# A change to a kernel

A Trainium2 kernel in raw Bass. Each change is traced through the code before it is run; then its result is given, and at the end why.

## The inputs

From the reference program:

~~~python
D_MODEL = 1024
BATCH = 1
SEQ = 256
DEPTH = 2
DEC_BATCH = 8
DEC_SEQ = 4
PAST_LEN = 1024
PAGE_SIZE = 128
HEAD_DIM = 64
ROT_DIM = HEAD_DIM // 4
ROPE_THETA = 500000.0
NORM_EPS = 1e-6
SCALE = HEAD_DIM ** -0.5
NEG_INF = -1e30
TINY = 1e-30
FORCE = 1e9
DIL_PATTERNS = ((128, 1), (512, 4), (2048, 16))
N_DIL = len(DIL_PATTERNS)
A_HEADS = 8
A_KV = 2
A_REP = A_HEADS // A_KV
A_WIDTH = A_HEADS * HEAD_DIM
A_QBLOCK = 128
B_WIDTH = D_MODEL // 2
CONV_W = 3
C_HEADS = 8
C_KV = 2
C_REP = C_HEADS // C_KV
C_WIDTH = C_HEADS * HEAD_DIM
CMP_LEN = 32
CMP_STRIDE = 16
CMP_HIDDEN = 2 * HEAD_DIM
SLC_BLOCK = 64
SLC_TOP = 16
WIN_C = 512
BAND = 128
C_QBLOCK = 64
N_NSA_ROWS = 4
N_BRANCH = 3
IN_NAMES = tuple(n for n, _ in IN_SPLITS)
IN_OFFSETS = tuple(int(v) for v in np.cumsum([w for _, w in IN_SPLITS])[:-1])
N_IN = sum(w for _, w in IN_SPLITS)
kernel_name = 'hybrid_dilated_conv_nsa_decoder_step'
~~~

The reference program's inputs, by name, type and shape:

~~~text
x_prompt: float32 [1, 256, 1024]
x_sample: float32 [8, 4, 1024]
cache_dil1_kv: float32 [2, 8, 128, 2, 2, 64]
cache_dil4_kv: float32 [2, 8, 512, 2, 2, 64]
cache_dil16_kv: float32 [2, 8, 1024, 2, 2, 64]
cache_win_kv: float32 [2, 8, 512, 2, 2, 64]
state_conv: float32 [2, 8, 2, 512]
cache_nsa_kv: float32 [2, 80, 128, 4, 2, 64]
page_table: int32 [8, 8]
norm_g: float32 [2, 1024]
w_in: float32 [2, 1024, 9752]
conv_w: float32 [2, 3, 512]
cmp_pe_k: float32 [2, 32, 64]
cmp_pe_v: float32 [2, 32, 64]
cmp_wk1: float32 [2, 2048, 128]
cmp_wk2: float32 [2, 128, 64]
cmp_wv1: float32 [2, 2048, 128]
cmp_wv2: float32 [2, 128, 64]
w_up_a: float32 [2, 512, 1024]
w_up_b: float32 [2, 512, 1024]
w_up_c: float32 [2, 512, 1024]
w_out: float32 [2, 1024, 1024]
final_norm_g: float32 [1024]
~~~

## The kernel

This version passes the check below. Parts that the changes do not touch are left out, as marked.

~~~python
import concourse.bass as bass
from concourse import mybir
import collections
import itertools
import numpy as np
FP32 = mybir.dt.float32
BF16 = mybir.dt.bfloat16
I32 = mybir.dt.int32
R32 = mybir.dt.float32r
ALU = mybir.AluOpType
ACT = mybir.ActivationFunctionType
AX = mybir.AxisListType
P = 128
D_MODEL = 1024
KT = D_MODEL // P
DEPTH = 2
SEQ = 256
REQ = 8
NEW = 4
NS = REQ * NEW
T = SEQ + NS
PROMPT_STORES = 3
POOL_PAGES = 15
POOL_PAGES_FIRST = 8
NEW_STORES = 3
PAST = 1024
PAGE = 128
PAGES = PAST // PAGE
HD = 64
HALF_ROT = 8
THETA = 500000.0
KV = 2
REP = 4
HEADS = KV * REP
EPS = 1e-6
NEG = -1e30
SCALE = HD ** -0.5
WIDTH = 512
WT = WIDTH // P
CMP_LEN, CMP_STRIDE, SLC = 32, 16, 64
NCP = (SEQ - CMP_LEN) // CMP_STRIDE + 1
NROW = (SEQ // 2 + 16) // 8
POS_ROW = SEQ // 2 // 8
NCS = (PAST - CMP_LEN) // CMP_STRIDE + 1
NBLK = PAST // SLC
NPH = (REQ * PAGES * 5) // 4
D1, D4, D16, WIN = 128, 512, 1024, 512
K16 = D16 // 16 * NEW
HB = 2
RB = REQ // HB
PARTS = (P, P, NS)
TOK0 = (0, P, 2 * P)
G_TOK = 7
KEYED = ("d1", "d4", "d16", "win", "slc")
NK = len(KEYED)
VW = NK * P
VCOL = {n: P * i for i, n in enumerate(KEYED)}
A_TYPES = ("d1", "d4", "d16")
FILLS_BANK = (("A", 0, REP - 1), ("A", 1, REP - 1), ("C", 1, REP - 1))
TILES = [("k", t) for t in KEYED] + [("cmp", 0), ("cmp", 1)] + [("q", t, r) for t in range(4) for r in range(REP)] + \
        [("v", t) for t in KEYED]
V_SLC = TILES.index(("v", "slc"))
V_FIRST, K_SLC = TILES.index(("v", "d1")), TILES.index(("k", "slc"))
RAW_AFTER = {("q", 2, 0): ("k", 0, 1), ("q", 3, 0): ("q", 0, 1), ("v", "d1"): ("q", 1, 1), ("v", "slc"): ("k", 1, 0)}
ROPE_AT = {4: ("k", 0, 0), 5: ("k", 1, 0), 7: ("k", 0, 1)} | {9 + 4 * t + 2 * h: ("q", t, h) for t in range(4) for h in range(2)}
NORM_AT = {10 + 2 * i: i for i in range(KT)}
MIX = P + K16 + 3 * NS
S_MIX, S_WIN = D4, D4 + MIX
S_WNEW = S_WIN + WIN
S_SNEW = S_WNEW + NS
S_SLC = S_SNEW + NS
S_CMP = S_SLC + PAST
S_ALL = S_CMP + 64
MASK_COLS = dict(a=3 * 256, c=256, cmp0=256, cmp1=256, sd4=D4, smix0=MIX, smix1=MIX, swin=WIN,
                 smisc0=P, smisc1=P)
def mask_at():
    at, out = 0, {}
    for name, n in MASK_COLS.items():
        out[name] = (at, at + n)
        at += n
    return out, at
class Now:
    layer = 0
def of_layer(key, layer):
    return (Now.layer if layer is None else layer, key)
class Signal:
    def __init__(self, nc, name, keys, by=1):
        self.sem, self.by, self.name = nc.alloc_semaphore(name), by, name
        self.place = {k: i + 1 for i, k in enumerate(keys)}
        assert len(self.place) == len(keys), name
        self.raised = 0
    def inc(self, key, layer=None):
        self.raised += 1
        assert self.place[of_layer(key, layer)] == self.raised, (self.name, key)
        return self.sem, self.by
    def at(self, key, layer=None):
        return self.sem, self.by * self.place[of_layer(key, layer)]
class Ring:
    def __init__(self, nc, name, keys, n, by=1, parts=lambda key: 1, free=True, first=0, given=(), restart=False,
# ... lines 100 to 102 left out
        self.full = [nc.alloc_semaphore(f"{name}{b}_full") for b in range(n)]
        self.free = [nc.alloc_semaphore(f"{name}{b}_free") for b in range(n)] if free else None
        self.released = set()
        self.slot, self.nth, self.fills, self.last = {}, {}, {}, {}
# ... lines 107 to 115 left out
    def buf(self, key, layer=None):
        return self.slot[of_layer(key, layer)]
    def fill(self, key, layer=None):
        return self.full[self.buf(key, layer)], self.by
    def is_full(self, key, layer=None):
        return self.full[self.buf(key, layer)], self.by * self.fills[of_layer(key, layer)]
    def release(self, key):
        k = of_layer(key, None)
        assert k not in self.released, k
        self.released.add(k)
        return self.free[self.slot[k]], 1
    def is_free(self, key):
        return self.free[self.buf(key)], self.nth[of_layer(key, None)] - 1
    def is_used(self, key, layer=None):
        return self.free[self.buf(key, layer)], self.nth[of_layer(key, layer)]
    def before(self, key):
        return self.last[of_layer(key, None)]
def wait(eng, sem_value):
    if sem_value[1] > 0:
        eng.wait_ge(*sem_value)
def prompt_units():
    return [(br, qt, r) for br in "AC" for qt in range(2) for r in range(REP)]
FEATS = [("za", kt) for kt in range(WT)] + [("zc", kt) for kt in range(WT)] + \
        [(kind, kt) for kt in range(WT) for kind in ("h", "c", "b", "zb")]
def unit_types(u):
    br, qt, _ = u
    if br == "C":
        return [("slc", "win")]
    return [A_TYPES] if qt == 0 else [A_TYPES[0:2], A_TYPES[2:3]]
def unit_chunks(u):
    return [(t, kb) for types in unit_types(u) for t in types for kb in range(u[1] + 1)]
def unit_turns(u):
    pieces = [(i, g) for i in range(len(unit_chunks(u))) for g in range(KV)]
    return [pieces[j:j + 4] for j in range(0, len(pieces), 4)]
def turns_in(u, part):
    n = len(unit_turns(u))
    return range(min(n, 2)) if part == 0 else range(2, n)
def steps(layer):
    out = []
    def splits(item, *quarters):
        return [(kind, item, q) for q in quarters for kind in ("round", "split")]
    def of_tile(kind, n):
        return (kind, ("tok", n // 4) if n < len(TILES) else ("feat", 0), n % 4)
    def tile_splits(*places):
        return [of_tile(kind, n) for n in places for kind in ("round", "split")]
# ... lines 161 to 186 left out
    def next_feat():
        n = len(FEATS) - len(feats)
        return [("feat",) + feats.pop(0)] + ([("pages", 0)] if n == 20 else [("pages", 1), ("pages", 2)] if n == 23 else [])
    coming = {kind: iter(range(4, len(FEATS))) for kind in ("round", "split")}
    def ahead(kind):
        return [(kind, ("feat", n // 4), n % 4) for n in itertools.islice(coming[kind], 1)]
    tail = lambda i: [("pturn", units[i], 1)] if i >= 0 and len(unit_turns(units[i])) > 2 else []
    pieces = [(hb, kind, bp, lh) for hb in range(HB) for kind in range(2) for bp in range(2) for lh in range(2)]
    begun = iter(pieces)
    begin = lambda: [(kind,) + z for z in itertools.islice(begun, 1) for kind in ("pround", "psplit")]
    w1_split = lambda kind, part: [("wround", kind, part), ("wsplit", kind, part)]
    blocks = {(0, 1): [("gates",)], (4, 1): [("vstack",)], (10, 0): [("ghid",)],
              (11, 0): [("ghidt",)], (12, 0): [("gkc",)], (13, 0): [("cscore", 0)], (14, 0): [("cturn", 0)],
              (14, 1): [("cpv", 0), ("gateC", 0)], (15, 0): [("cscore", 1)] + begin(), (15, 1): begin()}
    for i, u in enumerate(units):
        out.append(("score", u, 0))
        if i == 0:
            out.append(("gct",))
        second = (lambda kind: ahead(kind)) if i % 2 else (lambda kind: [])
        out += tail(i - 2) if u[0] == "C" else []
        out += ahead("round") + ([("gkcr",)] if i == 13 else []) + ahead("split") +             {13: w1_split(0, 0), 15: w1_split(0, 1)}.get(i, [])
        if len(unit_types(u)) == 2:
            out += next_feat() + tail(i - 2) + second("round") + [("score", u, 1)] + second("split") + late
        else:
            out += [("exp", u)] + next_feat() + (tail(i - 2) if u[0] == "A" else []) + second("round") + late + \
                [("scale", u)] + second("split")
        late = []
        if i >= 2:
            out.append(("pv", units[i - 2]))
            if units[i - 2][0] == "A" and units[i - 2][2] == REP - 1:
                late = [("gateA", units[i - 2][1])]
        if len(unit_types(u)) == 2:
            out.append(("exp", u))
        out += blocks.get((i, 0), [])
        if i >= 1:
            out.append(("pturn", units[i - 1], 0))
        if i % 2:
            out += next_feat()
        if len(unit_types(u)) == 2:
            out.append(("scale", u))
        out += blocks.get((i, 1), [])
    done = iter(pieces)
    def piece(*between):
        z = next(done)
        ends = z[3] and z[0:3] != (1, 1, 1)
        return [("hid",) + z, *between] + [("hpost",) + z[0:3]] * ends + begin() + [("htail",) + z[0:3]] * ends
    out += [("sscore", 0, "d4"), ("pv", units[-2])] + piece() + w1_split(1, 0) + \
           [("sscore", 0, "mix"), ("cturn", 1), ("pturn", units[-1], 0), ("sexp", 0, "A")] + piece() + \
           [("cpv", 1), ("pv", units[-1]), ("gateC", 1)] + w1_split(1, 1) + \
           [("sscore", 0, "win"), ("sscore", 0, "new")] + piece() + \
           [("sturn", 0, "d4")] + piece() + \
           [("spv", 0, "d4"), ("sturn", 0, "mix"), ("sexp", 0, "win")] + piece() + \
           [("spv", 0, "mix"), ("sturn", 0, "anew"), ("kc", 0)] + \
           piece(("spv", 0, "anew"), ("soA", 0)) + piece(("sscore", 0, "cmp"), ("sexp", 0, "cmp")) + \
           [("sgateA", 0), ("sscore", 1, "d4")] + piece(("cmpt", 0), ("sscore", 1, "mix"), ("sturn", 0, "win")) + \
           [("sexp", 1, "A")] + piece() + \
           [("vc", 0), ("spv", 0, "win"), ("sturn", 1, "d4")] + piece() + \
           [("spv", 1, "d4"), ("sturn", 1, "mix"), ("imp", 0)] + piece() + \
           [("impsum", 0), ("spv", 1, "mix"), ("sturn", 1, "anew")] + \
           piece(("spv", 1, "anew"), ("soA", 1)) + piece() + [("kc", 1)] + \
           piece(("sgateA", 1), ("sscore", 1, "win")) + piece() + \
           [("sscore", 1, "cmp"), ("sexp", 1, "cmp"), ("sscore", 0, "slc0"), ("sscore", 0, "slc1"), ("sexp", 0, "slc")] + piece()
    out += [("cmpt", 1), ("sturn", 0, "cnew"), ("sscore", 1, "new"), ("hpost", 1, 1, 1), ("htail", 1, 1, 1), ("sturn", 0, "slc0"), ("sexp", 1, "win"),
            ("imp", 1), ("spv", 0, "cnew"), ("sturn", 0, "slc1"), ("vc", 1), ("impsum", 1)] + splits(("gate", 0, 0), 0) + \
           [("sscore", 1, "slc0"), ("sscore", 1, "slc1")] + splits(("gate", 0, 0), 1) + [("sturn", 1, "win"), ("sexp", 1, "slc")] + \
           [("gate", 0, 0, 0), ("spv", 1, "win")] + splits(("gate", 0, 0), 2) + \
           [("gate", 0, 0, 1), ("spv", 0, "slc0"), ("spv", 0, "slc1"), ("sturn", 1, "cnew"), ("soC", 0)] + splits(("gate", 0, 0), 3) + \
           [("sturn", 1, "slc0"), ("spv", 1, "cnew"), ("gate", 0, 0, 2), ("sturn", 1, "slc1"), ("sgateC", 0),
            ("osplit", 0), ("spv", 1, "slc0")] + splits(("up", 0, 0), 0, 1) + \
           [("gate", 0, 0, 3), ("spv", 1, "slc1")] + splits(("up", 0, 0), 2, 3) + splits(("gate", 0, 1), 0) + \
           [("up", 0, 0, 0)] + splits(("gate", 0, 1), 1) + [("up", 0, 0, 1), ("up", 0, 0, 2)] + \
           splits(("up", 0, 1), 0) + [("up", 0, 0, 3), ("osplit", 1)] + splits(("up", 0, 1), 1)
    items = [(fh, i) for fh in range(2) for i in range(3)]
    for j, (fh, i) in enumerate(items):
        if j == 0:
            continue
        for q in range(4):
            out += [("gate", fh, i, q)]
            ahead, q2 = divmod(4 * j + q + 2, 4)
            if ahead < 6:
                out += splits(("gate",) + items[ahead], q2)
            out += [("up", fh, i, q)]
            if ahead == 6:
                out += splits(("down", 0), 2 * q2, 2 * q2 + 1)
            if q < 2 and j == 1:
                out += [("soC", 1)] if q == 0 else [("sgateC", 1), ("osplit", 2)]
            if ahead < 6:
                out += splits(("up",) + items[ahead], q2)
    return [(layer, s) for s in out]
def start(layer, i):
    return [(layer, ("start", i))] + [(layer, ("square", i))] * (layer > 0)
def program_steps():
    halves = lambda layer, q: [(layer, (kind, ("tok", 0), q)) for kind in ("round", "split")]
# ... lines 280 to 291 left out
def trunk_program(nc, a, o):
    ALL = program_steps()
    STEPS = [s for layer, s in ALL if layer == 0]
    LAYERS = range(DEPTH)
    UNITS = prompt_units()
    MASK, NMASK = mask_at()
    SBUF_BASE = -(-nc.sbuf_base // 32) * 32
    of = lambda *kinds: [s for s in STEPS if s[0] in kinds]
# ... lines 300 to 302 left out
    def sb(name, shape, dt=FP32):
        place[name] = row_end[0]
        n = int(np.prod(shape[1:])) * (2 if dt == BF16 else 4)
        row_end[0] += -(-n // 32) * 32
        return nc.alloc_sbuf_tensor_at(name, shape, dt, offset=SBUF_BASE + place[name])
    def rounded(name, shape, tail="_r"):
        return nc.alloc_sbuf_tensor_at(name + tail, shape, R32, offset=SBUF_BASE + place[name])
    x = sb("x", [P, KT, T])
    gT = sb("gT", [P, DEPTH + 1, KT])
# ... lines 312 to 340 left out
    old = kvp[:, 0:3072]
    hid = [old[:, 512 * i:512 * (i + 1)] for i in range(2)]
    hidp, hidt = old[:, 1024:1280], old[:, 1280:1536]
    by_kind = lambda z: z.rearrange("p (k g n) -> p k g n", k=2, g=KV)
# ... lines 345 to 361 left out
    ROWS = NROW - 1
# ... lines 363 to 367 left out
    PT = sb("PT", [P, 2, 768])
# ... lines 369 to 408 left out
    def col(at, n=1):
        return small[:, at:at + n]
# ... lines 411 to 424 left out
    ps = [nc.alloc_psum_tensor(f"bank{i}", [P, 512], FP32) for i in range(8)]
    pj_keys = []
    tr_keys, sc_keys, o_keys, pt_keys = [], [], [], []
    in_turn_bank = lambda s: s[0] == "kc" or s == ("impsum", 0)
    for layer, s in ALL:
        k = s[0]
        if k in ("proj", "gc", "feat", "gkc", "kc", "vc", "gate", "up", "down", "imp", "impsum") and not in_turn_bank(s):
            pj_keys.append((layer, s))
        if k in ("gates", "ghid"):
            pj_keys.append((layer, s))
        if k == "hid" and s[4] == 0:
            pj_keys.append((layer, s[0:4]))
        if in_turn_bank(s) or k in ("root", "rnt", "spread", "vturn", "gct", "ghidt", "cturn", "cmpt", "sturn", "sgateA", "sgateC"):
# ... lines 438 to 444 left out
        if k == "pv" and s[1][2] == 0:
            o_keys.append((layer, ("o",) + s[1][0:2]))
        if k == "spv" and s[2] == "d4":
            o_keys.append((layer, ("o", "s", s[1])))
        if k == "sturn":
            pt_keys.append((layer, s))
    PJ = Ring(nc, "proj_bank", pj_keys, 2)
    TR = Ring(nc, "turn_bank", tr_keys, 2)
    SC = Ring(nc, "score_bank", sc_keys, 2)
    O = Ring(nc, "out_bank", o_keys, 2)
    PTR = Ring(nc, "probT", pt_keys, 3, free=False)
# ... lines 456 to 467 left out
    BIG = Ring(nc, "big", layered(big_keys), 3, by=16, free=False, first=2, given=[(0, ("tok", 0))], restart=True)
    gate_keys = [("gate", fh, i) for fh in range(2) for i in range(3)] + [("down", nh) for nh in range(2)]
    up_keys = [("up", fh, i) for fh in range(2) for i in range(3)]
    GW = Ring(nc, "gate_weights", layered(gate_keys), 2, by=16, parts=lambda key: key != gate_keys[0], free=False, restart=True)
    UW = Ring(nc, "up_weights", layered(up_keys), 2, by=16, free=False, restart=True)
# ... lines 473 to 477 left out
    def ring_of(k):
        return GW if k in gate_keys else UW if k in up_keys else BIG
    plain = big
    def bigb(k, big=big):
        if k in up_keys:
            return big[2][:, 2048 * UW.buf(k):2048 * (UW.buf(k) + 1)]
        if k == gate_keys[0]:
            return (paged if big is plain else paged_r)[1][:, :]
        return big[ring_of(k).buf(k)][:, :]
    def low(k):
        return bigb(k, big_r)
    def halves_of(k):
        return {(2, UW.buf(k, 0))} if k in up_keys else set() if k == gate_keys[0] else {(ring_of(k).buf(k, 0), h) for h in range(2)}
    def place_used_by(layer, k):
        sooner = [(z, j) for z in range(layer + 1) for j in (loads if z < layer else loads[0:loads.index(k)])]
        latest = {half: [z for z in sooner if half in halves_of(z[1])][-1:] for half in halves_of(k)}
        return sorted({z[0] for z in latest.values() if z}, key=sooner.index)
    split_keys = [k for k in big_keys if k[0] in ("tok", "feat")]
    def high_buf(k):
        return (gate_keys if k in gate_keys else split_keys).index(k) % 2
    def high(k):
        if k in up_keys:
            return kvp_r[:, 1 - UW.buf(k), :]
        return paged_r[high_buf(k)][:, :]
    FIRST_GATE = [qTC_high[:, :], kvp_r[:, 1, 0:1024], kvp_r[:, 0, 0:1024], kvp_r[:, 0, 1024:2048]]
    def high_part(k, q):
        return FIRST_GATE[q] if k == gate_keys[0] else split_part(high(k), k, q)
    def split_part(z, k, q):
        n = z.shape[1] // 4
        return z[:, n * q:n * (q + 1)]
    def high_used_by(layer, k):
        for keys in (gate_keys, up_keys, split_keys):
            if k in keys and keys.index(k) >= 2:
                return layer, keys[keys.index(k) - 2]
        if k in split_keys and layer:
            return layer - 1, gate_keys[-2 + high_buf(k)]
        return None
    both = lambda *key: [key + (h,) for h in range(2)]
    page_keys = sum([both("cmp", which, hb) for hb in range(HB) for which in range(2)], []) + both("slc", 0, 1) + \
        both("slc", 0, 0) + [("slc", 1, 1, 0)] + both("slc", 1, 0) + [("slc", 1, 1, 1)]
    PAGE_PLACES = [paged[0], paged[1], big[0], long]
    PAGE_SLOTS = {("cmp", 0, 0): 1, ("cmp", 1, 0): 0, ("cmp", 0, 1): 1, ("cmp", 1, 1): 0, ("slc", 0, 1): 2,
                  ("slc", 0, 0): 1, ("slc", 1, 0): 0, ("slc", 1, 1): 3}
    HALF = RB * PAGES // 2
    def page_share(key, z):
        n = POOL_PAGES_FIRST if key[0:3] == ("cmp", 0, 0) else POOL_PAGES
        return [i for i in range(HALF * key[3], HALF * (key[3] + 1)) if (i % 2 == 0 and i < 2 * n) == (z == 0)]
    PG = [Ring(nc, f"pages_{who}", layered(page_keys), 8, by=16, parts=lambda key, z=z: len(page_share(key, z)),
               free=False, slots=lambda key: 2 * PAGE_SLOTS[key[0:3]] + key[3])
          for z, who in enumerate(("pool", "sp"))]
    def page_parts(piece):
        hb, kind, bp, lh = piece
        low = piece_rows(paged_r[PAGE_SLOTS[("cmp", kind, hb)]], piece)
        high = page_high[PIECES.index(piece) % 2].rearrange("p (m n) -> p m n", m=16)
        return [z.rearrange("p m (l n) -> p m l n", l=4) for z in (high, low)]
    def piece_rows(z, piece):
        _, _, bp, lh = piece
        rows = z[:, 2048 * bp:2048 * (bp + 1)].rearrange("p (m n) -> p m n", m=16)
        return rows[:, :, 64 * lh:64 * (lh + 1)]
    def piece_high(piece):
        return page_high[PIECES.index(piece) % 2].rearrange("p (m n) -> p m n", m=16)
    def pgb(key):
        return PAGE_PLACES[PAGE_SLOTS[key[0:3]]][:, :].rearrange("p (b g n) -> p b g n", b=RB, g=PAGES)
# ... lines 541 to 544 left out
    x_split = Signal(nc, "x_split", [z for z in all_of("start") if z[0] < DEPTH])
# ... lines 546 to 554 left out
    ROPED = [s[1:] for s in of("rope")]
# ... lines 556 to 565 left out
    HIDDEN = [s[0:4] for s in of("ghidt", "hid") if s[0] == "ghidt" or s[4] == 1]
    PIECES = [s[1:] for s in of("hid")]
# ... lines 568 to 583 left out
    dchain = nc.alloc_semaphore("dve_link")
    stored, stored_new = nc.alloc_semaphore("prompt_stored"), nc.alloc_semaphore("new_stored")
    copied = nc.alloc_semaphore("caches_copied")
    x_in = [nc.alloc_semaphore(f"x{i}_in") for i in range(KT // 2)]
    first_of_all_in, first_rounded, first_split = (nc.alloc_semaphore("first_half_" + z) for z in ("in", "rounded", "split"))
    first_in = [nc.alloc_semaphore(f"first_weights{q}_in") for q in range(4)]
    g_in, const_in, late_in = [nc.alloc_semaphore(n) for n in ("norm_g_in", "constants_in", "late_constants_in")]
    v_stacked = Signal(nc, "new_values_stacked", [(z, "all") for z in LAYERS])
    FIRST = gate_keys[0]
    first_half_in = [nc.alloc_semaphore(f"half_{i}_of_first_gate_in") for i in range(2)]
    x_kept = nc.dram_tensor("x_kept", [P, KT, T], FP32).ap()
    x_stored, x_back = nc.alloc_semaphore("x_stored"), nc.alloc_semaphore("x_back")
    set_up, y_ready, y_out = [nc.alloc_semaphore(n) for n in ("set_up", "y_ready", "y_out")]
    tanhs = [s for s in STEPS if s[0] == "gate" or (s[0] == "feat" and s[1][0] == "z")]
    tanh_slot = {s: i % 4 for i, s in enumerate(tanhs)}
    def tanh_free(s):
        i = tanhs.index(s)
        if i < 4:
            return None
        before = tanhs[i - 4]
        return PJ.is_used(before if before[0] == "feat" else ("up",) + before[1:])
    def pt_full(key):
        return TR.is_used(key + (len(unit_turns(key[1])) - 1,) if key[0] == "pturn" else key)
    def unit_used(u):
        return O.is_full(("o",) + u[0:2]) if u in FILLS_BANK else pv_done.at(("pv", u))
    def pt_used(layer, key):
        if key[2] == "slc1":
            return O.is_full(("o", "s", key[1]), layer)
        return pv_done.at(("spv",) + key[1:], layer)
    def pt_free(key):
        before = PTR.before(key)
        return pt_used(*before) if before else (None, 0)
    def big_used(layer, key):
# ... lines 617 to 623 left out
        if kind == "win":
            return pv_done.at(("spv", key[1], "win"), layer)
        if kind == "vA":
            return pv_done.at(("spv", key[1], "mix"), layer)
        return PJ.is_full(key + (3,), layer)
    def pages_used(layer, key):
        kind, which, hb, h = key
        if kind == "cmp":
            return PJ.is_full(("hid", hb, which, h), layer)
        return O.is_full(("o", "s", hb), layer) if which else SC.is_full(("sscore", hb, "slc1"), layer)
    SROWS = {"d4": (("A",), [(P * c, P) for c in range(4)]),
             "mix": ((), [(S_MIX + P * c, P) for c in range(3)]),
             "anew": ((), [(S_MIX + P + K16, 3 * NS)]),
             "win": (("win",), [(S_WIN + P * c, P) for c in range(4)]),
             "cnew": (("slc",), [(S_WNEW, NS), (S_SNEW, NS)]),
             "slc0": ((), [(S_SLC + P * c, P) for c in range(4)]),
             "slc1": ((), [(S_SLC + 512 + P * c, P) for c in range(4)])}
    SOFT = {"A": (0, 0, S_WIN, ("d4", "mix")), "cmp": (1, S_CMP, NCS, ("cmp",)),
            "win": (2, S_WIN, WIN + NS, ("win", "new")), "slc": (3, S_SNEW, NS + PAST, ("new", "slc0", "slc1"))}
    TOPS = {"A": col(211, 2), "cmp": col(213), "win": col(214, 2), "slc": col(208, 3)}
    SMASKED = {"d4": [(0, 0, D4, "sd4", 0, "A", 0)], "mix": [(S_MIX, 0, MIX, "smix%d", 0, "A", 1)],
               "win": [(S_WIN, 0, WIN, "swin", 0, "win", 0)], "cmp": [(S_CMP, 0, NCS, "smisc%d", 2 * NS, "cmp", 0)],
               "new": [(S_WNEW, 0, NS, "smisc%d", 0, "win", 1), (S_SNEW, NS, NS, "smisc%d", NS, "slc", 2)]}
    def conv_window(y):
        return y[:, SEQ + 2:SEQ + 2 + 6 * REQ].rearrange("p (b t) -> p b t", t=6)
    CONSTS = [(rot_c[:, :], a["rot_c"]), (rot_s[:, :], a["rot_s"]), (ident[:, :], a["ident"])]
    LATE = [(page_no[:, :], a["page_table"]), (identb[:, :], a["identb"]), (masks[:, :], a["masks"]),
# ... lines 651 to 653 left out
    def page_numbers(queue, z):
        queue.wait_ge(late_in, 16 * len(LATE))
        return [{i: queue.value_load(page_no[0:1, hb * RB * PAGES + i:hb * RB * PAGES + i + 1], min_val=0,
                                     max_val=NPH - 1) for h in range(2) for i in page_share(("cmp", 1 - z, hb, h), z)}
                for hb in range(HB)]
    def load_pages(queue, key, z, numbers):
# ... lines 660 to 664 left out
        elif key[0:3] == ("slc", 1, 1):
            queue.wait_ge(*PJ.is_full(("hid", 1, h, 1)))
        else:
            queue.wait_ge(*pages_used(*PG[z].before(key)))
# ... lines 669 to 672 left out
    with nc.Block() as block:
        @block.sync
        def _(sp):
            Now.layer = 0
            def load_x(i):
                sp.dma_start(x[:, 2 * i:2 * i + 2, :], a["x"][:, 2 * i:2 * i + 2, :]).then_inc(x_in[i], 16)
            def load_first(q):
                sp.dma_start(split_part(bigb(("tok", 0)), ("tok", 0), q), split_part(a["w_tok"][0, 0], ("tok", 0), q))\
                    .then_inc(first_in[q], 16)
            def load_first_half(h, sem):
                half = slice(512 * h, 512 * (h + 1))
                sp.dma_start(split_part(bigb(("tok", 0)), ("tok", 0), 0)[:, half],
                             split_part(a["w_tok"][0, 0], ("tok", 0), 0)[:, half]).then_inc(sem, 16)
# ... lines 686 to 698 left out
            for layer in LAYERS:
# ... lines 700 to 702 left out
                def copy_cache(name, b):
                    old, new = a["cache_" + name], o["kept_" + name]
                    n = old.shape[2]
                    src = old[layer, b, NEW:n, :].rearrange("n c -> (n c)").rearrange("(s e) -> s e", s=16)
                    dst = new[layer, b, 0:n - NEW, :].rearrange("n c -> (n c)").rearrange("(s e) -> s e", s=16)
                    sp.dma_start(dst, src).then_inc(copied, 16)
                for key in loads:
# ... lines 710 to 724 left out
                    elif key == ("gate", 1, 0):
                        sp.wait_ge(*PJ.is_full(("hid", 1, 0, 1)))
                        sp.dma_start(x[:, :, :], a["x"] if layer == 0 else x_kept).then_inc(x_back, 16)
                    for user in place_used_by(layer, key):
# ... lines 729 to 774 left out
        def _(pool):
# ... lines 776 to 779 left out
            def store(dst, src, done=stored_new):
                pool.dma_start(dst, src).then_inc(done, 16)
                return 1
            n_stores, n_new = 0, 0
            for layer, s in ALL:
# ... lines 785 to 797 left out
                    for j in (3, 0):
                        pool.wait_ge(*TR.is_used(("vturn", j)))
                    n_stores += store(o["values_prompt"][layer], v_prompt, stored)
                    n_new += store(o["values_new"][layer], v_new)
                elif k == "scale" and s[1][0] == "C":
                    u = s[1]
                    slot = UNITS.index(u) % 2
                    nk = P * (u[1] + 1)
                    pool.wait_ge(*weighed.at(u))
                    for z in range(2):
                        for g in range(KV):
                            part = prob[:, slot, g, nk * z:nk * (z + 1)]
                            last = nc.gpsimd.tensor_scalar(part, part, rec[slot][:, 2 * z + g:2 * z + g + 1], None, ALU.mult)
                    last.then_inc(*c_scaled.inc(u))
                elif k == "pages":
                    if s[1] == 1:
                        pool.wait_ge(*u_state.at("all"))
                        n_new += store(o["conv_state_out"][layer], ustate[:, :, :])
                    for page_key in page_keys[2 * s[1]:2 * s[1] + 2] if s[1] < 2 else page_keys[4:]:
                        load_pages(pool, page_key, 0, numbers)
            assert n_stores == PROMPT_STORES * DEPTH and n_new == NEW_STORES * DEPTH
            pool.wait_ge(stored, 16 * n_stores)
            pool.wait_ge(stored_new, 16 * n_new)
        @block.tensor
        def _(pe):
            mm = nc.tensor.matmul
            def precise(out, lhs, rhs, n, weights, quarter, ready=None):
                pe.wait_ge(*split_done.at(("split", weights, quarter)))
                for c in range(n):
                    if ready:
                        pe.wait_ge(*ready(c))
                    (lh, ll), (rh, rl) = lhs(c), rhs(c)
                    for i, (l, r) in enumerate(((lh, rh), (lh, rl), (ll, rh))):
                        last = mm(out, l, r, start=(c == 0 and i == 0), stop=(c == n - 1 and i == 2))
                return last
            def parts_of(key, q4):
                n = WT if key in up_keys else KT
                return [z.rearrange("p (k n) -> p k n", k=n) for z in (high_part(key, q4), split_part(low(key), key, q4))]
            def transposes(key, parts):
                wait(pe, TR.is_free(key))
                for i, (out, in_) in enumerate(parts):
                    n = in_.shape[0]
                    last = nc.tensor.transpose(out, in_, ident[0:n, 0:n])
                last.then_inc(*TR.fill(key))
            for layer, s in ALL:
                Now.layer = layer
                k = s[0]
                if k == "root":
                    pe.wait_ge(set_up, 4)
                    wait(pe, TR.is_free(s))
                    if layer < DEPTH:
                        pe.wait_ge(*summed.at(("square", KT - 1)))
                        mm(tr(s)[:, 0:T], ones[:, :], total[:, 0:T], start=True, stop=True).then_inc(*TR.fill(s))
                        continue
                    pe.wait_ge(*summed.at(("square", KT - 2)))
                    for n, part in enumerate((total, squared_x[(KT - 1) % 2])):
                        if n:
                            pe.wait_ge(*squared.at(("square", KT - 1)))
                        for tt in range(3):
                            last = mm(tr(s)[:, tt:tt + 1], part[:, P * tt:P * (tt + 1)], ones[:, 0:1],
                                      start=(n == 0 and tt == 0), stop=(n == 1), skip_group_check=True)
                    last.then_inc(*TR.fill(s))
                elif k == "rnt":
                    pe.wait_ge(*inverted.at(("root",)))
                    pe.wait_ge(const_in, 16 * len(CONSTS))
                    transposes(s, [(tr(s)[0:PARTS[tt], tt:tt + 1], rnB[0:1, TOK0[tt]:TOK0[tt] + PARTS[tt]])
                                   for tt in range(3)])
                elif k == "spread":
                    pe.wait_ge(*inverted.at(("root",)))
                    wait(pe, TR.is_free(s))
                    for tt, n in enumerate(PARTS):
                        last = mm(tr(s)[:, P * tt:P * tt + n], rn[0:n, tt:tt + 1].to_broadcast([n, P]), ident[0:n, 0:n],
                                  start=True, stop=True, skip_group_check=True)
                    last.then_inc(*TR.fill(s))
                elif k == "proj":
# ... lines 873 to 891 left out
                elif k == "gc":
# ... lines 893 to 895 left out
                    for n, (c, part) in enumerate((c, part) for c in range(2) for part in (xnT_high, xnT_low)):
                        for j in range(4):
                            last = mm(pj(s)[32 * j:32 * (j + 1), 0:T], w_gc[:, 2 * j + c, :],
                                      part[:, 2 * j + c, :].bitcast(FP32), start=(n == 0), stop=(n == 3),
                                      skip_group_check=True)
                    last.then_inc(*PJ.fill(s))
                elif k == "gct":
# ... lines 903 to 906 left out
                    for tt in range(3):
                        last = mm(tr(s)[0:PARTS[tt], 32 * tt:32 * tt + 24], gcT[:, TOK0[tt]:TOK0[tt] + PARTS[tt]],
                                  group_sum[:, :], start=True, stop=True, skip_group_check=True)
                    last.then_inc(*TR.fill(s))
                elif k == "vturn":
# ... lines 912 to 929 left out
                elif k == "score":
# ... lines 931 to 937 left out
                    for i, t in enumerate(unit_types(u)[j]):
                        for g in range(KV):
# ... lines 940 to 942 left out
                            last = mm(sc(s + (g,))[:, i * nk:(i + 1) * nk], q, kT[rows, KEYED.index(t), 0:nk],
                                      start=True, stop=True, skip_group_check=True)
                            if t == unit_types(u)[j][-1]:
                                last.then_inc(*SC.fill(s + (g,)))
# ... lines 947 to 954 left out
                elif k == "pv":
# ... lines 956 to 962 left out
                    for i, (t, kb) in enumerate(chunks):
                        for g in range(KV):
                            last = mm(ob(okey)[HD * g:HD * (g + 1), P * r:P * (r + 1)],
                                      v_prompt[:, kb, VCOL[t] + HD * g:VCOL[t] + HD * (g + 1)],
                                      PTp[:, P * (KV * i + g):P * (KV * i + g + 1)], start=(i == 0 and r == 0),
                                      stop=(i == len(chunks) - 1 and br == "A"), skip_group_check=True)
                    last.then_inc(*(O.fill(okey) if u in FILLS_BANK else pv_done.inc(s)))
                elif k == "ghid":
# ... lines 971 to 973 left out
                    for l in range(16):
                        for kind in range(2):
                            for g in range(KV):
                                at = 32 * (KV * kind + g)
                                last = mm(pj(s)[at:at + ROWS, 0:P], cT[:, kind, g, l:l + 8 * (ROWS - 1) + 1:8],
                                          w1[:, kind, l, :], start=(l == 0), stop=(l == 15), skip_group_check=True)
                    last.then_inc(*PJ.fill(s))
                elif k == "ghidt":
                    pe.wait_ge(*PJ.is_used(("ghid",)))
                    transposes(s, [(tr(s)[:, 0:P], g_rows)])
                elif k == "gkc":
                    pe.wait_ge(*hid_done.at(("ghidt",)))
                    wait(pe, PJ.is_free(s))
                    for g in range(KV):
                        mm(pj(s)[HD * g:HD * (g + 1), 0:NCP], w2[:, 0, :], g_hid[:, NCP * g:NCP * (g + 1)],
                           start=True, stop=True, skip_group_check=True)
                    for g in range(KV):
                        last = mm(pj(s)[0:NCP, P + HD * g:P + HD * (g + 1)], g_hid[:, NCP * (KV + g):NCP * (KV + g + 1)],
                                  w2[:, 1, :], start=True, stop=True, skip_group_check=True)
                    last.then_inc(*PJ.fill(s))
                elif k == "gates":
                    pe.wait_ge(*TR.is_used(("gct",)))
                    wait(pe, PJ.is_free(s))
                    for hb in range(HB):
                        last = mm(pj(s)[:, 32 * hb:32 * hb + 24], pick[:, hb, :], gct[0:NS, 2, :], start=True, stop=True,
                                  skip_group_check=True)
                    last.then_inc(*PJ.fill(s))
                elif k == "cscore":
# ... lines 1002 to 1005 left out
                    mm(sc(s)[:, 0:256], identb[:, :], masks[:, m0:m1], start=True, stop=False,
                       skip_group_check=True)
                    both = sc(s)[:, 0:256].rearrange("p (g r n) -> p r g n", g=KV, r=REP)
                    for r in range(REP):
                        last = mm(both[:, r, :, :], qTC[:, r, qt * P:(qt + 1) * P], kcz[:, :, :], start=False,
                                  stop=True, skip_group_check=True)
                    last.then_inc(*SC.fill(s))
                elif k == "cturn":
# ... lines 1014 to 1016 left out
                elif k == "cpv":
# ... lines 1018 to 1021 left out
                    for r in range(REP):
                        for g in range(KV):
                            last = mm(ob(okey)[HD * g:HD * (g + 1), P * r:P * (r + 1)],
                                      vcz[:, 256 * g + HD * r:256 * g + HD * (r + 1)], cpt(qt)[:, P * g:P * (g + 1)],
                                      start=False, stop=True, skip_group_check=True)
                    if qt == 0:
                        last.then_inc(*O.fill(okey))
                elif k == "hid":
                    _, hb, kind, bp, lh = s
                    key = s[0:4]
# ... lines 1032 to 1037 left out
                    for j in range(4):
                        for part in (1, 0):
# ... lines 1040 to 1043 left out
                            for n, (w, r) in enumerate(((wh, ph), (wh, pl), (wl, ph))):
                                last = mm(out, w, r[:, :, j, :], start=(lh == 0 and j == 0 and part == 1 and n == 0),
                                          stop=(lh == 1 and j == 3 and n == 2), skip_group_check=True)
                    last.then_inc(*(PJ.fill(key) if lh else half_done.inc(s[1:])))
                elif k == "kc":
                    pe.wait_ge(*hid_done.at(("hid", s[1], 0, 1)))
                    wait(pe, TR.is_free(s))
                    for g in range(KV):
                        last = mm(tr(s)[HD * g:HD * (g + 1), 0:256], w2[:, 0, :], hid[0][:, 256 * g:256 * (g + 1)],
                                  start=True, stop=True, skip_group_check=True)
                    last.then_inc(*TR.fill(s))
                elif k == "vc":
                    pe.wait_ge(*hid_done.at(("hid", s[1], 1, 1)))
                    wait(pe, PJ.is_free(s))
                    for b in range(RB):
# ... lines 1059 to 1073 left out
                    def q(t, b=None):
                        return qblk[:, t, hb, :] if b is None else qblk[:, t, hb, 32 * b:32 * (b + 1)]
                    def add(out, qs, ks):
                        return mm(out, qs, ks, start=True, stop=True, skip_group_check=True)
# ... lines 1078 to 1203 left out
        def _(act):
# ... lines 1205 to 1207 left out
            for layer, s in ALL:
# ... lines 1209 to 1266 left out
                elif k == "round":
# ... lines 1268 to 1276 left out
                    if item == ("gate", 0, 0):
                        act.wait_ge(*(PJ.is_full(("hid", 1, 1, 1)), PJ.is_full(("hid", 1, 1, 1)),
                                      PJ.is_full(("vc", 1)), hid_done.at(("hid", 1, 1, 1)))[q])
                    elif item == ("gate", 0, 1):
                        act.wait_ge(*PJ.is_full(("gate", 0, 0, 3)))
                    elif item == ("up", 0, 0):
                        act.wait_ge(*(PJ.is_full(("gate", 0, 0, 1)) if q < 2 else pv_done.at(("spv", 1, "cnew"))))
                        if q == 2:
                            act.wait_ge(stored_new, 16 * NEW_STORES * (layer + 1))
# ... lines 1286 to 1359 left out
                elif k == "pround":
# ... lines 1361 to 1368 left out
                    else:
                        before = PIECES[n - 2]
                        act.wait_ge(*(PJ.is_full(("hid",) + before[0:3]) if before[3] else half_done.at(before)))
                    f(piece_high(s[1:]), piece_rows(PAGE_PLACES[PAGE_SLOTS[("cmp", kind, hb)]], s[1:]), ACT.Copy)\
                        .then_inc(*pages_rounded.inc(s[1:]))
# ... lines 1374 to 1428 left out
        def _(dve):
# ... lines 1430 to 1436 left out
            def link(ins):
                n_link[0] += 1
                ins.then_inc(dchain, 1)
                dve.wait_ge(dchain, n_link[0])
            def split(high, low, full):
                link(v.tensor_copy(high, full))
                return v.tensor_tensor(low, full, high.bitcast(FP32), ALU.subtract)
            SWAP = [i ^ HALF_ROT if i < 2 * HALF_ROT else i for i in range(32)]
            def turn_pairs(part, turned):
                n = part.shape[1]
                cos, sin = (rot_n[:, z, :].unsqueeze(1).to_broadcast([P, n, T]) for z in range(2))
                link(v.stream_shuffle(turned, part, SWAP))
                v.tensor_tensor(turned, turned, sin, ALU.mult)
                link(v.tensor_tensor(part, part, cos, ALU.mult))
                return part, turned
            a_mask, c_mask = [masks[:, MASK[z][0]:MASK[z][1]].rearrange("p (t n) -> p t n", n=256) for z in "ac"]
            def masked_max(out, scores, mask, nk, top):
                out, scores = (z.rearrange("p (t n) -> p t n", n=nk) for z in (out, scores))
                return v.tensor_tensor_reduce(out, scores, mask, 1.0, -3e38, ALU.add, ALU.max, top)
            for layer, s in ALL:
# ... lines 1457 to 1710 left out
                elif k == "htail":
# ... lines 1712 to 1714 left out
                    if hb:
                        dve.wait_ge(*(PJ.is_full(("vc", 0)) if kind else TR.is_full(("kc", 0))))
                    by_g = lambda z: z.rearrange("p (g n) -> p g n", g=KV)
                    v.scalar_tensor_tensor(by_g(hid[kind])[:, :, P * bp:P * (bp + 1)], by_g(hidt), 1.0, by_g(hidp),
# ... lines 1719 to 1804 left out
                elif k in ("soA", "soC"):
# ... lines 1806 to 1808 left out
                    if k == "soA":
                        dve.wait_ge(*pv_done.at(("spv", hb, "anew")))
                        link(v.tensor_scalar(scoef[:, 0:2], row_kv[:, :], srec[hb][:, 0:1], None, ALU.mult))
                        terms = [(0, scoef[:, 0:1]), (HD, scoef[:, 1:2])]
# ... lines 1813 to 1874 left out
def constants():
# ... lines 1876 to 1879 left out
    def rot(pos):
        ang = pos.astype(f)[:, None] * inv[None, :]
        cos, sin = np.cos(ang).astype(f), np.sin(ang).astype(f)
        return np.concatenate([cos, cos], 1), np.concatenate([-sin, sin], 1)
# ... lines 1884 to 1896 left out
    row = np.arange(P)
# ... lines 1898 to 1916 left out
    for qt in range(2):
        ok = (CMP_STRIDE * n + CMP_LEN - 1 <= row[:, None] + P * qt) & (n < NCP)
        m["cmp%d" % qt] = np.tile(ok, (1, HEADS))
# ... lines 1920 to 1926 left out
        upto, same = mine & (jn % NEW <= t), mine & (jn % NEW == t)
# ... lines 1928 to 1930 left out
    at, total = mask_at()
# ... lines 1932 to 1937 left out
SPLITS = dict(q_a=3 * WIDTH, k_a=384, v_a=384, z_a=WIDTH, h_b=WIDTH, b_b=WIDTH, c_b=WIDTH, z_b=WIDTH, q_c=WIDTH,
              kv_c=768, g_c=24, z_c=WIDTH, g_merge=3 * D_MODEL)
def tiles(w, n):
    d, kk, cols = w.shape
    m = min(n, P)
    return np.ascontiguousarray(w.reshape(d, kk // P, P, cols // n, n // m, m).transpose(0, 3, 2, 4, 1, 5)
                                .reshape(d, cols // n, P, kk // P * n))
def layouts(x_prompt, x_sample, cache_dil1_kv, cache_dil4_kv, cache_dil16_kv, cache_win_kv, state_conv, cache_nsa_kv,
            page_table, norm_g, w_in, conv_w, cmp_pe_k, cmp_pe_v, cmp_wk1, cmp_wk2, cmp_wv1, cmp_wv2, w_up_a, w_up_b,
            w_up_c, w_out, final_norm_g):
    A = {}
    D = DEPTH
    x = np.concatenate([x_prompt.reshape(SEQ, D_MODEL), x_sample.reshape(NS, D_MODEL)])
    A["x"] = x.reshape(T, KT, P).transpose(2, 1, 0)
    at, cols = 0, {}
# ... lines 1953 to 1955 left out
    def by_rep(w):
        return w.reshape(D, D_MODEL, KV, REP, HD).transpose(0, 1, 3, 2, 4).reshape(D, D_MODEL, WIDTH)
# ... lines 1958 to 1989 left out
    def keys(*ks):
        z = np.concatenate(ks, 2).reshape(D, HB, RB, -1, P)
        return z.transpose(0, 1, 4, 2, 3)
    def values(*vs):
        z = np.concatenate(vs, 2).reshape(D, HB, RB, -1, P, P)
        return z.transpose(0, 1, 4, 2, 3, 5).reshape(D, HB, P, RB, -1)
# ... lines 1996 to 2008 left out
OUTS = {"y": (P, KT, T), "conv_state_out": (DEPTH, P, WT, 2 + 2 * REQ), "keys_prompt": (DEPTH, P, NK, SEQ),
# ... lines 2010 to 2013 left out
def kernel(**inputs):
# ... lines 2015 to 2020 left out
    a = {k[3:]: nc.dram_tensor(k, v.shape, mybir.dt.from_np(v.dtype), kind="ExternalInput").ap()
         for k, v in arrays.items()}
    o = {k: nc.dram_tensor("out_" + k, shape, FP32, kind="ExternalOutput").ap() for k, shape in OUTS.items()}
# ... lines 2024 to 2034 left out
    def rows(*zs):
        z = np.stack(zs, 2)
        return z.reshape(DEPTH, z.shape[1], len(zs), KV, HD)
# ... lines 2038 to 2049 left out
~~~

## The check

Each version is built for the chip and then run in the instruction-level simulator with its race detector on. The run must end, and the outputs must be finite and agree with the reference within bounds. A version can fail by a data race, a semaphore race, a deadlock, NaN or inf, wrong values, a read of memory that it has not written, or a refusal by the build. The simulator fills memory that was never written with NaN and refuses most reads of bytes that still belong to an earlier tile. The race detector takes semaphore waits and drains, with what follows from them, as order. Queue order serves between TensorE's matmuls and transposes, except in the row-tile case below; on another engine it does not order a compute instruction's write after an earlier compute instruction's read, whatever the distance. It also counts as data races, when nothing orders them, two engines on one PSUM bank and 32-partition quadrant, reads included; two matmuls from different row tiles of one tiling mode into one bank and quadrant; and two Pool instructions in which different Q7 cores both read or both write the same 16 partitions, the cores being counted from each operand's start partition. A wait on an engine's compute instruction covers its earlier compute instructions. Most reads of SBUF or PSUM bytes last written under another tensor's name are refused, padding included.

## Change 1, to the kernel above

~~~diff
--- before.py
+++ after.py
@@ -828,7 +828,9 @@
                         pe.wait_ge(*ready(c))
                     (lh, ll), (rh, rl) = lhs(c), rhs(c)
                     for i, (l, r) in enumerate(((lh, rh), (lh, rl), (ll, rh))):
-                        last = mm(out, l, r, start=(c == 0 and i == 0), stop=(c == n - 1 and i == 2))
+                        for at in range(0, P, 64):
+                            last = mm(out, l[at:at+64, :], r[at:at+64, :], start=(c == 0 and i == 0 and at == 0),
+                                      stop=(c == n - 1 and i == 2), skip_group_check=True)
                 return last
             def parts_of(key, q4):
                 n = WT if key in up_keys else KT
~~~

### Trace

1. The diff has one hunk, in `precise`, inside the PE block. One 128-row matmul per pass becomes two matmuls over `l[at:at+64, :]`, `r[at:at+64, :]` with `at` in 0 and 64. Both write the same `out`. `start` now also needs `at == 0`, `stop` is unchanged, and `skip_group_check=True` is added. No semaphore, buffer or tag is new.

2. Are the loops still a complete sum? `range(0, P, 64)` with P = 128 gives 0 and 64, so the slices cover rows 0..63 and 64..127 once each. For a token or gate weight `parts_of` uses n = KT = 8. The first trip c=0, i=0 emits the (lh, rh) rows 0..63 and then 64..127. A middle trip c=4, i=1 emits the same pair for (lh, rl). The last trip c=7, i=2 emits it for (ll, rh). The count goes from 24 to 48. Arithmetically the total is the old contraction in smaller terms.

3. Are the accumulation flags sound? Only c=0, i=0, at=0 has `start=True`. By the Trainium skill's PSUM page, that matmul clears the bits of the bank and its written quadrants, overwrites, and sets its columns' bits. The second one, at=64, has no start and writes the same `out`, so it finds the bits set and adds. `stop` is true for both halves at c=7, i=2; the page says that `last_mm` has no observable effect. The extra argument `skip_group_check=True` already stands on many `mm` calls. If the writes happened in series, no wrong value would come from the flags.

4. Are the new operands legal? `high_part` and `low` are 128-partition views rearranged only in the free dimension, and an activation operand of the `xnT_high` kind carries 128 rows. Start partitions 0 and 64 are possible row tile positions. `l` and `r` keep their free sizes, so the output shape does not change. Reads lie inside the bytes that the old 128-row matmuls read, and the waits in `precise` still precede both halves. The callers' lines are left out, but nothing printed points to a refusal.

5. Which part of the array does each half use? A contraction over 64 rows starting at partition 0 sits in row tile 0, and one starting at 64 sits in row tile 64, both of the same 64-row tiling. The old form used all 128 rows, a single row tile, so queue order was enough between consecutive writes to `out`.

6. Does anything order at=0 before at=64? The lines between them are only the loop header. `pe.wait_ge(*ready(c))` runs at most once per c, before the three passes, and it concerns the activation operand. No matmul inside `precise` increments a semaphore; only the returned `last` can be given one by the caller. So at c=0, i=0 the pair goes out back to back with no wait. The check states that queue order serves TensorE instructions except across row tiles. The PSUM page says that different row tiles must not access one bank at the same time, and that two such writes into one bank × quadrant raise the collision error or give wrong sums.

7. Do the two writes really share bank and quadrant? `out` is the same access pattern in both calls, so every quadrant and column coincides. The pattern repeats in reverse: at=64 of pass i is followed by at=0 of pass i+1. Every `precise` call has this, whichever tile it serves.

8. Does other code carry the same form? In `score`, `kT[rows, ...]` goes to `sc(s + (g,))`, a separate score key for each g. In `cscore`, `kcz[:, :, :]` uses all partitions for both groups. In `spread`, `rn[0:n]` starts at row 0 with its own columns for each n = 128, 128, 32, so these are not two row tiles of one mode. None of these gives the new pair an order.

9. After the caller's increment on `last`, waiting engines are covered for earlier TensorE instructions, so evacuation of the bank is not the primary problem. Ranking: the row-tile conflict inside `precise` is certain from its first call on every schedule. Flags, sums and operands close in steps 2 to 4. The forecast is a data race reported on a PSUM bank between the at=0 and at=64 matmuls.

Verdict before the run: it fails with a data race (chance of passing: 4 in 100).

### Result

The version failed with a data race.

~~~text
PsumBankConflict: PSUM bank conflict (core 0): PE WRITE(bank1) and the earlier PE WRITE(bank1) both use PSUM bank 1, partitions 0-31, and nothing orders them: the earlier instruction is PE instruction #25 and engine PE is only synchronized with PE instructions through #0. PSUM collision: two Tensor Engine matmuls from different row tiles (stationary operands at SBUF partitions 0 and 64, tiling mode 64x128) write the same PSUM bank quadrant (partitions 0-127 and 0-127) without ordering. The PE array runs different row tiles of one tiling mode concurrently; on trn2 this is NRT error 1004 (PSUM_COLLISION) at 4 or more fp32 columns per matmul and silently wrong sums at 1-2 columns.
Prior Instruction I-3810 :  PE Matmult wait:S[x_split]>=1 out=[dt.float32@bank1_set:[[512, 128], [1, 288]]] in=[dt.float32r@short_r_92_set:[[3072, 64], [1, 288]], dt.float32r@paged0_r_104_set+1024:[[4096, 64], [1, 128]]] start_tensor_calc=True stop_tensor_calc=False tile_size=(64, 128) tile_position=(0, 0) 
Current Instruction I-3811 :  PE Matmult out=[dt.float32@bank1_set:[[512, 128], [1, 288]]] in=[dt.float32r@short_r_92_set+196608:[[3072, 64], [1, 288]], dt.float32r@paged0_r_104_set+263168:[[4096, 64], [1, 128]]] start_tensor_calc=False stop_tensor_calc=False tile_size=(64, 128) tile_position=(64, 0) 
~~~

## Trying a fix

Step 6 found this. Instructions I-3810 and I-3811 are the at=0 and at=64 halves at c=0, i=0: tile_position (0, 0) and (64, 0), mode 64x128, both writing [128, 288] in bank1. PE instruction #25 has PE order only through #0.

~~~diff
--- before.py
+++ after.py
@@ -583,4 +583,5 @@
     pv_done = sig("values_weighted", [s for s in of("pv", "spv") if s[-1] not in FILLS_BANK + ("slc1",)])
     dchain = nc.alloc_semaphore("dve_link")
+    row_link = nc.alloc_semaphore("pe_row_link")
     stored, stored_new = nc.alloc_semaphore("prompt_stored"), nc.alloc_semaphore("new_stored")
     copied = nc.alloc_semaphore("caches_copied")
@@ -822,14 +823,19 @@
         def _(pe):
             mm = nc.tensor.matmul
+            n_row_link = [0]
             def precise(out, lhs, rhs, n, weights, quarter, ready=None):
                 pe.wait_ge(*split_done.at(("split", weights, quarter)))
-                for c in range(n):
-                    if ready:
-                        pe.wait_ge(*ready(c))
-                    (lh, ll), (rh, rl) = lhs(c), rhs(c)
-                    for i, (l, r) in enumerate(((lh, rh), (lh, rl), (ll, rh))):
-                        for at in range(0, P, 64):
+                for at in range(0, P, 64):
+                    if at:
+                        n_row_link[0] += 1
+                        last.then_inc(row_link, 1)
+                        pe.wait_ge(row_link, n_row_link[0])
+                    for c in range(n):
+                        if ready and at == 0:
+                            pe.wait_ge(*ready(c))
+                        (lh, ll), (rh, rl) = lhs(c), rhs(c)
+                        for i, (l, r) in enumerate(((lh, rh), (lh, rl), (ll, rh))):
                             last = mm(out, l[at:at+64, :], r[at:at+64, :], start=(c == 0 and i == 0 and at == 0),
-                                      stop=(c == n - 1 and i == 2), skip_group_check=True)
+                                      stop=(c == n - 1 and i == 2 and at == 64), skip_group_check=True)
                 return last
             def parts_of(key, q4):
~~~

All rows 0..63 now run in one row tile, and a completion wait stands before rows 64..127, so the only change of tile inside a call is ordered. Each increment follows the previous wait, so the count is exact. All ready(c) waits precede the second half. Risks are one more semaphore against the limit, and a left-out caller that makes two calls into one bank, which likely does not exist since each step has its own PJ key. Chance of passing: 85 in 100.

The patched version passed the check.

The run confirms that one wait between the two row groups orders them; the patched version was not run on a chip. The patch cures the fault and keeps all the half-height matmuls, 48 in a call with n = 8. It gives up the change's alternation of halves within a pass and any overlap of the two row tiles within a call. The forecast's "each step has its own PJ key" is false: two `hid` steps share `s[0:4]`, and `kc` uses the turn bank, though the printed matmuls of both stand outside `precise`. Its view of left-out callers was a guess.

## Why change 1 failed

Row tiles of one tiling mode may not write one PSUM bank and quadrant at the same time, and software must order them; the check's rules and the Trainium skill's PSUM page both say so. Before the change each matmul in `precise` used all 128 rows in a single row tile, so queue order protected consecutive writes to `out`. A chip would be harmed: the page measured an error or silently wrong sums for such pairs.

The trace in hindsight. The forecast was right. Step 6 decided it: no wait falls between the halves, and queue order does not serve across row tiles. Steps 5 and 7 supplied the row tiles and the shared bank and quadrant. The counts in step 2 recompute: 8 × 3 = 24 and 24 × 2 = 48. Step 8 looked at three siblings and did not examine `gc`, `pv` and `gkc`. Their printed operands, such as `w_gc[:, 2 * j + c, :]`, `v_prompt[:, kb, ...]` and `w2[:, 0, :]`, take all partitions, so j and g choose output partitions or columns and not another row tile. Step 4 rested partly on callers' lines left out. The results settle that doubt, since the build accepted the operands in the failing version, and the patched version, which keeps the same slices, passed.

To carry over. When a matmul's contraction is split into partition slices that accumulate into one output, compare the slices' start partitions: different row tiles of one tiling mode writing one PSUM bank and quadrant, even at disjoint columns, need a wait or an explicit drain between them, because TensorE queue order does not cover that case. With two slices, grouping the matmuls by row tile leaves one such boundary inside each output's sum.
